# Point in the blocked down projection at which the residual tiles are allocated and loaded

A Trainium2 kernel in Tile, reviewed for correctness before it was run.

## The reference

~~~python
import jax
import jax.numpy as jnp
from jax import lax
import numpy as np
D_MODEL = 1024
BATCH = 1
SEQ = 1024
DEPTH = 2
CHUNK = 64
EPS = 1e-6
NEG_INF = -1e30
RET_HEADS = 4
RET_QK_DIM = 128
RET_V_DIM = 256
ATT_HEADS = 8
ATT_HEAD_DIM = 64
ATT_PAST_CHUNKS = 8
MAX_REL = 128
SGU_BLOCK = 128
SGU_GROUPS = 8
SGU_WIDTH = 2048
FFN_HIDDEN = 2816
CONV_WIDTH = 3
RET_QK_W = RET_HEADS * RET_QK_DIM
RET_V_W = RET_HEADS * RET_V_DIM
ATT_W = ATT_HEADS * ATT_HEAD_DIM
AB_IN_W = 2 * RET_QK_W + 2 * RET_V_W + 3 * ATT_W
AB_OUT_W = RET_V_W + ATT_W
N_EVEN = (DEPTH + 1) // 2
N_ODD = DEPTH // 2
kernel_name = "hybrid_retention_chunkattn_gmlp_convffn"
def rms_norm(x, g):
    xf = x.astype(jnp.float32)
    y = xf * lax.rsqrt(jnp.mean(xf * xf, axis=-1, keepdims=True) + EPS)
    return (y * g.astype(jnp.float32)).astype(x.dtype)
def layer_norm(x, g, b):
    xf = x.astype(jnp.float32)
    mu = jnp.mean(xf, axis=-1, keepdims=True)
    var = jnp.mean(jnp.square(xf - mu), axis=-1, keepdims=True)
    y = (xf - mu) * lax.rsqrt(var + EPS)
    return (y * g.astype(jnp.float32) + b.astype(jnp.float32)).astype(x.dtype)
def rotary(x, pos):
    half = x.shape[-1] // 2
    inv = 1.0 / (10000.0 ** jnp.linspace(0.0, 1.0, half, dtype=jnp.float32))
    ang = pos.astype(jnp.float32)[:, None] * inv[None, :]
    cos = jnp.cos(ang)[None, :, None, :]
    sin = jnp.sin(ang)[None, :, None, :]
    xf = x.astype(jnp.float32)
    x1, x2 = xf[..., :half], xf[..., half:]
    return jnp.concatenate([x1 * cos - x2 * sin, x1 * sin + x2 * cos], axis=-1)
def retention(q, k, v):
    B, T, H, dk = q.shape
    dv = v.shape[-1]
    nc = T // CHUNK
    f32 = jnp.float32
    log_g = jnp.log1p(-jnp.exp2(-5.0 - jnp.arange(H, dtype=f32)))
    qc = q.astype(f32).reshape(B, nc, CHUNK, H, dk)
    kc = (k.astype(f32) * dk ** -0.5).reshape(B, nc, CHUNK, H, dk)
    vc = v.astype(f32).reshape(B, nc, CHUNK, H, dv)
    idx = jnp.arange(CHUNK, dtype=f32)
    d_intra = jnp.exp(log_g[:, None, None] * jnp.abs(idx[:, None] - idx[None, :]))
    s = jnp.einsum('bnihd,bnjhd->bnhij', qc, kc) * d_intra
    o_intra = jnp.einsum('bnhij,bnjhe->bnihe', s, vc)
    k_dec = jnp.exp(log_g[None, :] * (CHUNK - 1 - idx)[:, None])
    q_dec = jnp.exp(log_g[None, :] * (idx + 1.0)[:, None])
    chunk_dec = jnp.exp(log_g * CHUNK)
    def step(state, inp):
        qn, kn, vn = inp
        o = jnp.einsum('bihd,bhde->bihe', qn * q_dec[None, :, :, None], state)
        state = state * chunk_dec[None, :, None, None] + jnp.einsum(
            'bjhd,bjhe->bhde', kn * k_dec[None, :, :, None], vn)
        return state, o
    init = jnp.zeros((B, H, dk, dv), f32)
    _, o_inter = lax.scan(step, init, (qc.swapaxes(0, 1), kc.swapaxes(0, 1), vc.swapaxes(0, 1)))
    o = o_intra + o_inter.swapaxes(0, 1)
    return o.reshape(B, T, H, dv)
def _chunk_attn_one_head(args):
    q, k, v, rel_bias = args
    B, T, d = q.shape
    nc = T // CHUNK
    nb = ATT_PAST_CHUNKS + 1
    qc = q.reshape(B, nc, CHUNK, d)
    pad = ((0, 0), (ATT_PAST_CHUNKS * CHUNK, 0), (0, 0))
    kp = jnp.pad(k, pad).reshape(B, nc + ATT_PAST_CHUNKS, CHUNK, d)
    vp = jnp.pad(v, pad).reshape(B, nc + ATT_PAST_CHUNKS, CHUNK, d)
    band_idx = jnp.arange(nc)[:, None] + jnp.arange(nb)[None, :]
    kb = kp[:, band_idx].reshape(B, nc, nb * CHUNK, d)
    vb = vp[:, band_idx].reshape(B, nc, nb * CHUNK, d)
    s = jnp.einsum('bnid,bnjd->bnij', qc, kb).astype(jnp.float32) * (d ** -0.5)
    qpos = jnp.arange(CHUNK) + ATT_PAST_CHUNKS * CHUNK
    kpos = jnp.arange(nb * CHUNK)
    rel = jnp.clip(qpos[:, None] - kpos[None, :], -MAX_REL, MAX_REL) + MAX_REL
    s = s + rel_bias.astype(jnp.float32)[rel][None, None]
    valid = jnp.repeat(band_idx >= ATT_PAST_CHUNKS, CHUNK, axis=1)
    s = jnp.where(valid[None, :, None, :], s, NEG_INF)
    p = jax.nn.softmax(s, axis=-1).astype(v.dtype)
    o = jnp.einsum('bnij,bnjd->bnid', p, vb)
    return o.reshape(B, T, d)
def chunk_rel_attention(q, k, v, rel_bias):
    o = lax.map(_chunk_attn_one_head,
                (q.transpose(2, 0, 1, 3), k.transpose(2, 0, 1, 3), v.transpose(2, 0, 1, 3), rel_bias))
    return o.transpose(1, 2, 0, 3)
def ab_mixer(h, w_in, w_out, rel_bias, pos):
    B, T, _ = h.shape
    z = h @ w_in
    splits = [RET_QK_W, 2 * RET_QK_W, 2 * RET_QK_W + RET_V_W, 2 * RET_QK_W + 2 * RET_V_W,
              2 * RET_QK_W + 2 * RET_V_W + ATT_W, 2 * RET_QK_W + 2 * RET_V_W + 2 * ATT_W]
    q_a, k_a, v_a, g_a, q_b, k_b, v_b = jnp.split(z, splits, axis=-1)
    q_a = rotary(q_a.reshape(B, T, RET_HEADS, RET_QK_DIM), pos)
    k_a = rotary(k_a.reshape(B, T, RET_HEADS, RET_QK_DIM), pos)
    r = retention(q_a, k_a, v_a.reshape(B, T, RET_HEADS, RET_V_DIM))
    mu = jnp.mean(r, axis=-1, keepdims=True)
    var = jnp.mean(jnp.square(r - mu), axis=-1, keepdims=True)
    r = ((r - mu) * lax.rsqrt(var + EPS)).reshape(B, T, RET_V_W)
    y_a = (jax.nn.silu(g_a.astype(jnp.float32)) * r).astype(h.dtype)
    y_b = chunk_rel_attention(q_b.reshape(B, T, ATT_HEADS, ATT_HEAD_DIM),
                              k_b.reshape(B, T, ATT_HEADS, ATT_HEAD_DIM),
                              v_b.reshape(B, T, ATT_HEADS, ATT_HEAD_DIM),
                              rel_bias).reshape(B, T, ATT_W)
    return jnp.concatenate([y_a, y_b.astype(h.dtype)], axis=-1) @ w_out
def sgu_mixer(h, w_in, ln_g, ln_b, w_s, b_s, w_out):
    B, T, _ = h.shape
    z = jax.nn.gelu(h @ w_in)
    u, v = jnp.split(z, 2, axis=-1)
    v = layer_norm(v, ln_g, ln_b)
    nb = T // SGU_BLOCK
    vg = v.reshape(B, nb, SGU_BLOCK, SGU_GROUPS, SGU_WIDTH // SGU_GROUPS)
    i = jnp.arange(SGU_BLOCK)
    mask = (i[None, :] // CHUNK) <= (i[:, None] // CHUNK)
    w = jnp.where(mask[None], w_s, jnp.zeros_like(w_s))
    mixed = jnp.einsum('gij,bnjgc->bnigc', w, vg) + b_s.T[None, None, :, :, None]
    y = u * mixed.reshape(B, T, SGU_WIDTH)
    return y @ w_out
def conv_ffn(h, w_up, conv_w, conv_b, w_down):
    z = h @ w_up
    c = z.shape[-1]
    z = lax.conv_general_dilated(z, conv_w[:, None, :].astype(z.dtype), window_strides=(1,),
                                 padding=[(CONV_WIDTH - 1, 0)],
                                 dimension_numbers=('NWC', 'WIO', 'NWC'),
                                 feature_group_count=c) + conv_b
    gate, up = jnp.split(z, 2, axis=-1)
    return (jax.nn.gelu(gate) * up) @ w_down
def setup_inputs(seed: int = 0) -> dict:
    key = jax.random.key(seed)
    ks = jax.random.split(key, 20)
    n = jax.random.normal
    f32 = jnp.float32
    nr = 2 * MAX_REL + 1
    return {
        "x": n(ks[0], (BATCH, SEQ, D_MODEL), f32),
        "attn_norm_g": 1.0 + 0.02 * n(ks[1], (DEPTH, D_MODEL), f32),
        "ffn_norm_g": 1.0 + 0.02 * n(ks[2], (DEPTH, D_MODEL), f32),
        "ab_w_in": n(ks[3], (N_EVEN, D_MODEL, AB_IN_W), f32) * D_MODEL ** -0.5,
        "ab_w_out": n(ks[4], (N_EVEN, AB_OUT_W, D_MODEL), f32) * AB_OUT_W ** -0.5,
        "ab_rel_bias": 0.1 * n(ks[5], (N_EVEN, ATT_HEADS, nr), f32),
        "c_w_in": n(ks[6], (N_ODD, D_MODEL, 2 * SGU_WIDTH), f32) * D_MODEL ** -0.5,
        "c_ln_g": 1.0 + 0.02 * n(ks[7], (N_ODD, SGU_WIDTH), f32),
        "c_ln_b": 0.02 * n(ks[8], (N_ODD, SGU_WIDTH), f32),
        "c_w_s": n(ks[9], (N_ODD, SGU_GROUPS, SGU_BLOCK, SGU_BLOCK), f32) * SGU_BLOCK ** -0.5,
        "c_b_s": 1.0 + 0.02 * n(ks[10], (N_ODD, SGU_GROUPS, SGU_BLOCK), f32),
        "c_w_out": n(ks[11], (N_ODD, SGU_WIDTH, D_MODEL), f32) * SGU_WIDTH ** -0.5,
        "ffn_w_up": n(ks[12], (DEPTH, D_MODEL, 2 * FFN_HIDDEN), f32) * D_MODEL ** -0.5,
        "ffn_conv_w": n(ks[13], (DEPTH, CONV_WIDTH, 2 * FFN_HIDDEN), f32) * CONV_WIDTH ** -0.5,
        "ffn_conv_b": 0.02 * n(ks[14], (DEPTH, 2 * FFN_HIDDEN), f32),
        "ffn_w_down": n(ks[15], (DEPTH, FFN_HIDDEN, D_MODEL), f32) * FFN_HIDDEN ** -0.5,
        "final_norm_g": 1.0 + 0.02 * n(ks[16], (D_MODEL,), f32),
    }
def reference(x, attn_norm_g, ffn_norm_g, ab_w_in, ab_w_out, ab_rel_bias, c_w_in, c_ln_g,
              c_ln_b, c_w_s, c_b_s, c_w_out, ffn_w_up, ffn_conv_w, ffn_conv_b, ffn_w_down,
              final_norm_g):
    h = x
    pos = jnp.arange(x.shape[1])
    for layer in range(DEPTH):
        hn = rms_norm(h, attn_norm_g[layer])
        i = layer // 2
        if layer % 2 == 0:
            h = h + ab_mixer(hn, ab_w_in[i], ab_w_out[i], ab_rel_bias[i], pos).astype(h.dtype)
        else:
            h = h + sgu_mixer(hn, c_w_in[i], c_ln_g[i], c_ln_b[i], c_w_s[i], c_b_s[i],
                              c_w_out[i]).astype(h.dtype)
        h = h + conv_ffn(rms_norm(h, ffn_norm_g[layer]), ffn_w_up[layer], ffn_conv_w[layer],
                         ffn_conv_b[layer], ffn_w_down[layer]).astype(h.dtype)
    return rms_norm(h, final_norm_g)
_first_inputs = setup_inputs
def setup_inputs(seed=0):
    import zlib
    import numpy as np
    out = dict(_first_inputs(seed))
    spreads = {}
    factors = {'ab_rel_bias': 8.0,
     'c_ln_g': 31.094,
     'c_ln_b': 31.494,
     'c_b_s': 27.528,
     'ffn_conv_b': 2.79,
     'final_norm_g': 8.143,
     'ffn_norm_g': 2.829}
    for name, (base, spread) in spreads.items():
        noise = np.random.default_rng([zlib.crc32(name.encode()), seed]).standard_normal(out[name].shape)
        drawn = base * np.exp(spread * noise) if base else spread * noise
        out[name] = jnp.asarray(drawn.astype(out[name].dtype))
    for name, factor in factors.items():
        out[name] = (out[name] * factor).astype(out[name].dtype)
    return out
_narrow_inputs = setup_inputs
def setup_inputs(seed=0):
    out = dict(_narrow_inputs(seed))
    wider = {'c_ln_g': 4.66, 'c_ln_b': 4.69, 'c_b_s': 4.69, 'final_norm_g': 3.2}
    for name, times in wider.items():
        mean = out[name].mean()
        out[name] = (mean + times * (out[name] - mean)).astype(out[name].dtype)
    return out
_drawn_inputs = setup_inputs
def setup_inputs(seed=0):
    import zlib
    import numpy as np
    out = dict(_drawn_inputs(seed))
    spreads = {}
    factors = {}
    for name, (base, spread) in spreads.items():
        noise = np.random.default_rng([zlib.crc32(name.encode()), seed]).standard_normal(out[name].shape)
        drawn = base * np.exp(spread * noise) if base else spread * noise
        out[name] = jnp.asarray(drawn.astype(out[name].dtype))
    for name, factor in factors.items():
        out[name] = (out[name] * factor).astype(out[name].dtype)
    return out
~~~

## The kernel before

This version deadlocked:

~~~text
DeadlockException: Deadlock detected!
Tile bb1_14514 (needed by I-14515, InstDMACopy from kernel.py::788) is waiting for a slot of tag 'bb' of pool 'sgu' (bufs=1); all of that tag's slots are held by bb0_14442.
Tile wT2_14704 (needed by I-14705, InstDMACopy from kernel.py::785) is waiting for a slot of tag 'wT' of pool 'sgu' (bufs=2); all of that tag's slots are held by wT0_14439, wT1_14511.
Tile bs2_14709 (needed by I-14710, InstDMACopy from kernel.py::790) is waiting for a slot of tag 'bs' of pool 'sgu' (bufs=2); all of that tag's slots are held by bs0_14444, bs1_14516.
Tile d0b111_10741 (needed by I-10895, InstDMACopy from kernel.py::522) is waiting for a slot of tag 'q8' of pool 'q' (bufs=1); all of that tag's slots are held by T3_1_0_7975.
Tile d0b112_10742 (needed by I-11035, InstDMACopy from kernel.py::522) is waiting for a slot of tag 'q9' of pool 'q' (bufs=1); all of that tag's slots are held by T3_1_1_7976.
Tile d0a220_10746 (needed by I-11102, InstDMACopy from kernel.py::525) is waiting for a slot of tag 'q7' of pool 'q' (bufs=1); all of that tag's slots are held by T2_1_1_7922.
Tile d0a221_10747 (needed by I-11252, InstDMACopy from kernel.py::525) is waiting for a slot of tag 'q10' of pool 'q' (bufs=1); all of that tag's slots are held by B22_1_0_8023.
Tile a0_20_10722 (needed by I-10865, InstActivation from kernel.py::696) is waiting for a slot of tag 'h2' of pool 'h' (bufs=1); all of that tag's slots are held by d0h2_10733.
[cut]
~~~

Parts that the change does not touch are left out, as marked.

~~~python
import math
from contextlib import ExitStack
import concourse.bass as bass
import concourse.tile as tile
from concourse import mybir
from concourse.masks import make_identity
from concourse._compat import with_exitstack
F32 = mybir.dt.float32
F32R = mybir.dt.float32r
AF = mybir.ActivationFunctionType
ALU = mybir.AluOpType
PSUM = bass.MemoryType.PSUM
P = 128
T = 1024
NT = T // P
D = 1024
KT = D // P
EPS = 1e-6
NEG = -1e30
RH = 4
NF = 22
NG = 8
UNIT = 2048
GAMMA = [1.0 - 2.0 ** (-5 - h) for h in range(RH)]
class Weights:
# ... lines 26 to 29 left out
    def _load(self):
        n = len(self.raws)
        if n < len(self.blocks):
            t = self.rp.tile([P, UNIT], F32, tag="raw", name=f"raw{n}")
# ... lines 34 to 38 left out
    def _split(self):
        n = len(self.splits)
        if n < len(self.blocks):
            raw = self.raws[n]
            s = self.sp.tile([P, 2, UNIT], F32R, tag="split", name=f"split{n}")
# ... lines 44 to 60 left out
def heads(ctx, tc, x, ab_in, gains, bias_t, rot, rmask, rdec, y_dram, ident, neghalf):
    nc = tc.nc
    PE, ACT, DVE, POOL = nc.tensor, nc.scalar, nc.vector, nc.gpsimd
    S = ctx.enter_context(tc.tile_pool(name="S", bufs=1))
    rawp = ctx.enter_context(tc.tile_pool(name="rawp", bufs=2))
    splp = ctx.enter_context(tc.tile_pool(name="splp", bufs=2))
    hnp = ctx.enter_context(tc.tile_pool(name="hnp", bufs=1))
    small = ctx.enter_context(tc.tile_pool(name="small", bufs=4))
    blocks = [ab_in[n] for n in range(18)]
    W = None
    def sub_lo(lo, full, hi):
        DVE.tensor_tensor(lo, full, hi.bitcast(F32), ALU.subtract)
    def rstd_of(src, mul, add, name):
        v = small.tile([P, 1], F32, tag="var", name=f"var_{name}")
        r = small.tile([P, 1], F32, tag="rstd", name=f"rstd_{name}")
# ... lines 76 to 78 left out
    def load_gain(n):
        gb = hnp.tile([P, D], F32, tag="gain", name=f"gain{n}")
        nc.sync.dma_start(gb, gains[n].partition_broadcast(P))
        return gb
    def norm_rows(src, gb, t, name):
        ss = small.tile([P, 1], F32, tag="ss", name=f"ss_{name}")
# ... lines 85 to 87 left out
    class Norm:
# ... lines 89 to 92 left out
        def rows(self, tt):
            t = hnp.tile([P, D], F32, tag=f"hn{tt % 2}", name=f"hn{self.n}_{tt}")
# ... lines 95 to 110 left out
    def feat_major(o, w, col, hi, lo, half, between=None):
        for kt in range(KT):
            if between is not None and kt == KT // 2:
                between()
            c = slice(kt * 256 + col, kt * 256 + col + P)
# ... lines 116 to 122 left out
    hi = S.tile([P, KT, T], F32R, tag="S0", name="hi_ab")
    lo = S.tile([P, KT, T], F32R, tag="S1", name="lo_ab")
    mix = S.tile([P, 8192], F32, tag="S2", name="mix")
# ... lines 126 to 130 left out
    with ExitStack() as es:
        ab = es.enter_context(tc.tile_pool(name="ab", bufs=1))
        ps = es.enter_context(tc.tile_pool(name="ab_ps", bufs=2, space=PSUM))
        def dpsum(name):
            return ps.tile([P, 512], F32, tag="d", name=name)
        def load_x(tt):
            nc.sync.dma_start(mix[:, tt * D:(tt + 1) * D], x[tt])
        rot_sb = ab.tile([P, 2, NT, 64], F32, name="rot_sb")
        dec_sb = ab.tile([P, 2 * RH], F32, name="dec_sb")
        with tc.manual_schedule(engines={DVE.engine, ACT.engine, nc.sync.engine}):
            load_x(0)
            norm = Norm(0, lambda tt: mix[:, tt * D:(tt + 1) * D], hi, lo,
                        lambda name: ps.tile([P, 512], F32, tag="m", name=name))
            W = Weights(nc, rawp, splp, blocks)
# ... lines 145 to 158 left out
        qp = ab.tile([P, NT, P], F32, name="qp")
        kp = ab.tile([P, NT, P], F32, name="kp")
# ... lines 161 to 170 left out
        def attention_steps(r):
            cur, probs, ptss = {}, {}, {}
            def head(e):
                own, other = slice(64 * e, 64 * e + 64), slice(64 - 64 * e, 128 - 64 * e)
                b = ab.tile([P, 640], F32, tag="bias", name=f"bias_{r}_{e}")
# ... lines 176 to 179 left out
                qs = ab.tile([P, T], F32R, tag="qs", name=f"qs_{r}_{e}")
                k2 = ab.tile([P, 2, T], F32R, tag="k2", name=f"k2_{r}_{e}")
# ... lines 182 to 184 left out
                for c in (slice(0, 512), slice(512, 1024)):
                    ql = ab.tile([P, 512], F32R, tag="ql", name=f"ql_{r}_{e}_{c.start}")
# ... lines 187 to 190 left out
            def soft(i):
# ... lines 192 to 197 left out
                sc = ps.tile([P, 2, 512], F32, tag="sc", bufs=1, name=f"sc_{r}_{g}_{e}")
# ... lines 199 to 203 left out
                pr = ab.tile([P, 640], F32, tag="pr", bufs=3, name=f"pr_{r}_{g}_{e}")
                mx = small.tile([P, 1], F32, tag="mx", name=f"mx_{r}_{g}_{e}")
                sm = small.tile([P, 1], F32, tag="sm", name=f"sm_{r}_{g}_{e}")
# ... lines 207 to 215 left out
            def turn(i):
                e, g = divmod(i, NT)
                pr, b0, nb = probs.pop(i)
                pt = ps.tile([P, 1024], F32, tag="pt", bufs=1, name=f"ptp_{r}_{g}_{e}")
                pts = ab.tile([P, 640], F32, tag="pts", bufs=2, name=f"pts_{r}_{g}_{e}")
# ... lines 221 to 224 left out
            def value(i):
# ... lines 226 to 229 left out
                o = ps.tile([P, 512], F32, tag="m", name=f"ob_{r}_{g}_{e}")
# ... lines 231 to 237 left out
            def step(n):
                for fn, lag in ((value, 3), (turn, 2), (soft, 0)):
                    if n >= lag and order[n - lag] not in ("head", None):
                        fn(order[n - lag])
                if order[n] == "head":
                    if n == 0:
                        yt = hnp.tile([P, T], F32, tag="hn0", name=f"ytb{r}")
# ... lines 245 to 247 left out
        def retention_steps(r):
            gam = GAMMA[r]
            qkT, sT, ys, st = {}, {}, {}, {}
            mask = ab.tile([P, P], F32, tag="mask", bufs=2, name=f"mask{r}")
            nc.sync.dma_start(mask, rmask[:, r, :])
            stage = []
            def a(b):
                p = ps.tile([P, 512], F32, tag="m", name=f"rt_{r}_{b}")
                PE.transpose(p[:, 0:P], qp[:, b, :], ident)
                PE.transpose(p[:, P:2 * P], kp[:, b, :], ident)
                qkT[b] = ab.tile([P, 2 * P], F32, tag="qkT", bufs=2, name=f"qkT_{r}_{b}")
                ACT.activation(qkT[b], p[:, :2 * P], AF.Copy)
            def s(b):
                p = ps.tile([P, 512], F32, tag="m", name=f"rs_{r}_{b}")
                PE.matmul(p[:, :P], qkT[b][:, P:2 * P], qkT[b][:, 0:P], start=True, stop=True)
                sT[b] = ab.tile([P, P], F32, tag="sT", bufs=2, name=f"sT_{r}_{b}")
                DVE.tensor_tensor(sT[b], p[:, :P], mask, ALU.mult)
            def o(b):
                p = ps.tile([P, 512], F32, tag="m", name=f"ro_{r}_{b}")
# ... lines 267 to 269 left out
                if b < NT - 1:
                    PE.matmul(p[:, 256:512], kp[:, b, :], va[:, b, :], start=True, stop=True)
                    st[b + 1] = ab.tile([P, 256], F32, tag="state", bufs=2, name=f"st_{r}_{b}")
# ... lines 273 to 276 left out
                bs_ = small.tile([P, 6], F32, tag="bn", name=f"bn_{r}_{b}")
                mv = small.tile([P, 2], F32, tag="mv", name=f"mv_{r}_{b}")
# ... lines 279 to 281 left out
                ys[b] = ab.tile([P, 256], F32, tag="yrow", bufs=2, name=f"yrow_{r}_{b}")
                DVE.scalar_tensor_tensor(ys[b], p[:, 0:256], mv[:, 0:1], sg[:, b, :], ALU.subtract, ALU.mult)
                DVE.tensor_scalar(ys[b], ys[b], rs, None, ALU.mult)
            def t(b):
                p = ps.tile([P, 512], F32, tag="m", name=f"ry_{r}_{b}")
# ... lines 287 to 289 left out
                if b % 4 == 0:
                    stage_ = hnp.tile([P, 2, 512], F32, tag="hn1", name=f"yst_{r}_{b}")
# ... lines 292 to 303 left out
                steps.append(step)
            return steps
        def rotary(p, tt, r):
            pv = p.rearrange("p (t c) -> p t c", t=2)
            cos, sin = rot_sb[:, 0, tt:tt + 2, :], rot_sb[:, 1, tt:tt + 2, :]
            for base, dst, dec in ((0, qp, dec_sb[:, r:r + 1]), (P, kp, dec_sb[:, RH + r:RH + r + 1])):
                x1, x2 = pv[:, :, base:base + 64], pv[:, :, base + 64:base + P]
                d1, d2 = dst[:, tt:tt + 2, 0:64], dst[:, tt:tt + 2, 64:P]
                tmp = ab.tile([P, 2, 2, 64], F32, tag="rtmp", bufs=1, name=f"rtmp_{r}_{tt}_{base}")
                DVE.scalar_tensor_tensor(d1, x1, dec, cos, ALU.mult, ALU.mult)
                DVE.scalar_tensor_tensor(tmp[:, 0], x2, dec, sin, ALU.mult, ALU.mult)
                DVE.scalar_tensor_tensor(d2, x1, dec, sin, ALU.mult, ALU.mult)
                DVE.scalar_tensor_tensor(tmp[:, 1], x2, dec, cos, ALU.mult, ALU.mult)
                DVE.tensor_tensor(d1, d1, tmp[:, 0], ALU.subtract)
                DVE.tensor_tensor(d2, d2, tmp[:, 1], ALU.add)
        def tok_unit(name, evac):
            w = W.next()
            for tt in range(0, NT, 2):
                run_pending()
                p = dpsum(f"{name}_{tt}")
                tok_major(p[:, 0:256], w, hi, lo, tt)
                run_pending()
                tok_major(p[:, 256:512], w, hi, lo, tt + 1)
                evac(p, tt)
        def pair_view(p):
            return p.rearrange("p (t c) -> p t c", t=2)
        def ev_v(p, tt):
            ACT.activation(vb[:, tt:tt + 2, :], pair_view(p), AF.Copy)
        def ev_g(p, tt):
            s_ = sg[:, tt:tt + 2, :]
            ACT.activation(s_, pair_view(p), AF.Tanh, scale=0.5)
            DVE.scalar_tensor_tensor(s_, s_, 1.0, pair_view(p), ALU.add, ALU.mult)
        def ev_va(p, tt):
            ACT.activation(va[:, tt:tt + 2, :], pair_view(p), AF.Copy)
        for r in range(RH):
            slots[0] = 20 if r % 2 == 0 else 12
            if r % 2 == 0:
                tok_unit(f"vb{r}", ev_v)
            w = W.next()
            for j in range(2):
                for hf in range(2):
                    run_pending()
                    p = dpsum(f"qk{r}_{j}_{hf}")
                    feat_major(p, w, j * P, hi, lo, hf, run_pending)
                    dst = (qb, kb)[j][:, hf * 512:hf * 512 + 512]
                    ACT.activation(dst, p, AF.Copy, scale=0.125 if j == 0 else 1.0)
            assert len(pending) <= 5
            pending.extend(attention_steps(r))
            slots[0] = 24 if r < RH - 1 else 20
            def ev_qk(p, tt, r=r):
                rotary(p, tt, r)
            tok_unit(f"ga{r}", ev_g)
            tok_unit(f"va{r}", ev_va)
            tok_unit(f"qka{r}", ev_qk)
            flush()
            pending.extend(retention_steps(r))
        flush()
class Slot:
    def __init__(self, loads, prep, mm, post=None, pieces=1):
        self.loads, self.prep, self.mm, self.post, self.pieces = loads, prep, mm, post, pieces
        self.pre = []
N_RAW, N_SPLIT = 7, 6
class Stage2:
    def __init__(self, ctx, tc, ident, neghalf, small, dram, gains):
        self.tc, self.nc = tc, tc.nc
        self.ident, self.neghalf, self.small, self.dram, self.gains = ident, neghalf, small, dram, gains
        def pool(name, bufs=1, **kw):
            return ctx.enter_context(tc.tile_pool(name=name, bufs=bufs, reuse_waits="tile", **kw))
        self.qp, self.hp, self.xp = pool("q"), pool("h"), pool("x")
        self.rp, self.scp, self.spp = pool("rp", N_RAW), pool("sc", 5), pool("sp", N_SPLIT)
        self.ps = pool("ps2", space=PSUM)
        self.raw_live = 0
    def q(self, i, name, dt=F32R):
        return self.qp.tile([P, 4, 512], dt, tag=f"q{i}", name=name)
    def hx(self, i, name):
        if i == 4:
            return self.xp.tile([P, 2, D], F32, tag="x", name=name)
        return self.hp.tile([P, 2, D], F32, tag=f"h{i}", name=name)
    def bank(self, i, name):
        return self.ps.tile([P, 512], F32, tag=f"b{i}", name=name)
    def load(self, src, name):
        self.raw_live += 1
        t = self.rp.tile([P, 512], F32, tag="rp", name=name)
        self.nc.sync.dma_start(t, src)
        return t
    def free(self, n=1):
        self.raw_live -= n
    def sum_(self, a, b, op, name, out=None):
        t = self.scp.tile([P, 512], F32, tag="sc", name=name) if out is None else out
        self.nc.vector.tensor_tensor(t, a, b, op)
        return t
    def split(self, src, name):
        s = self.spp.tile([P, 2, 512], F32R, tag="sp", name=name)
        self.nc.scalar.activation(s[:, 0, :], src, AF.Copy)
        self.nc.vector.tensor_tensor(s[:, 1, :], src, s[:, 0, :].bitcast(F32), ALU.subtract)
        return s
    def mm3(self, o, lh, ll, rh, rl, first, last):
        mm = self.nc.tensor.matmul
        mm(o, lh, rh, start=first, stop=False, skip_group_check=True)
        mm(o, lh, rl, start=False, stop=False, skip_group_check=True)
        mm(o, ll, rh, start=False, stop=last, skip_group_check=True)
    def acc(self, dst, src):
        self.nc.vector.tensor_tensor(dst, dst, src, ALU.add)
    def copy(self, dst, src):
        self.nc.scalar.activation(dst, src, AF.Copy)
    def run(self, slots):
        nl = np_ = held = 0
        for i, s in enumerate(slots):
            while True:
                if np_ < len(slots) and (np_ <= i or held + slots[np_].pieces <= N_SPLIT):
                    while nl <= np_:
                        slots[nl].loads()
                        nl += 1
                    slots[np_].prep()
                    held += slots[np_].pieces
                    np_ += 1
                elif nl < len(slots) and self.raw_live + 2 <= N_RAW:
                    slots[nl].loads()
                    nl += 1
                else:
                    break
            for f in s.pre:
                f()
            s.mm()
            held -= s.pieces
            if s.post is not None:
                s.post()
    BLOCKS = {"B11": 0, "B21": 2, "T1": 4, "T2": 6, "T3": 8, "B22": 10, "T4": 12}
    def begin_norm(self, n, h, spill):
        self.nn, self.h, self.spill = n, h, spill
        self.gb = self.spp.tile([P, D], F32, tag="sp", name=f"gain{n}")
        self.nc.sync.dma_start(self.gb, self.gains[n].partition_broadcast(P))
        self.hn, self.B = {}, {}
    def block(self, key):
        if key not in self.B:
            i = self.BLOCKS[key]
            self.B[key] = [self.q(i + j, f"{key}_{self.nn}_{j}") for j in range(2)]
        return self.B[key]
    def rstd(self, src, mul, add, name):
        v = self.small.tile([P, 1], F32, tag="var", name=f"var_{name}")
        r = self.small.tile([P, 1], F32, tag="rstd", name=f"rstd_{name}")
        self.nc.vector.tensor_scalar(v, src, mul, add, ALU.mult, ALU.add)
        self.nc.gpsimd.tensor_tensor(r, v, self.neghalf, ALU.pow)
        return r
    def norm_rows(self, src, dst, name):
        ss = self.small.tile([P, 1], F32, tag="ss", name=f"ss_{name}")
        self.nc.scalar.activation(dst, src, AF.Square, accum_out=ss)
        r = self.rstd(ss, 1.0 / D, EPS, name)
        self.nc.vector.scalar_tensor_tensor(dst, src, r, self.gb, ALU.mult, ALU.mult)
    def rows(self, tt):
        a, b = divmod(tt, 2)
        if b == 0:
            self.hn[a] = self.q(12 + a % 2, f"hn{self.nn}_{a}", F32)
        hn = self.hn[a].rearrange("p (b c) d -> p b (c d)", b=2)[:, b, :]
        self.norm_rows(self.h[a][:, b, :], hn, f"n{self.nn}_{tt}")
        if b == 1 and self.spill is not None:
            self.nc.gpsimd.dma_start(self.spill[2 * a:2 * a + 2].rearrange("t p d -> p t d"), self.h[a])
    def cols(self, tt):
        a, b = divmod(tt, 2)
        hn = self.hn[a].rearrange("p (b c) d -> p b (c d)", b=2)[:, b, :]
        x = self.h[a][:, b, :].rearrange("p (k t) -> p k t", k=KT)
        for hf in range(2):
            p = self.bank(6 + hf, f"nt{self.nn}_{tt}_{hf}")
            for k in range(4):
                self.nc.tensor.transpose(p[:, k * P:(k + 1) * P], hn[:, (hf * 4 + k) * P:(hf * 4 + k + 1) * P],
                                         self.ident)
            pv = p.rearrange("p (k t) -> p k t", k=4)
            if tt < 4:
                hi, lo = self.block("B11" if hf == 0 else "B21")
                c = slice(tt * P, tt * P + P)
                self.copy(hi[:, :, c], pv)
                self.nc.vector.tensor_tensor(lo[:, :, c], pv, hi[:, :, c].bitcast(F32), ALU.subtract)
            self.copy(x[:, hf * 4:hf * 4 + 4, :], pv)
    def sums(self, key, j):
        v = [t.rearrange("p b (k t) -> p b k t", k=KT) for t in (self.h[j], self.h[2 + j])]
        x11, x21, x12, x22 = v[0][:, :, 0:4], v[0][:, :, 4:8], v[1][:, :, 0:4], v[1][:, :, 4:8]
        out, a, b = {"T1": (x11, x12, x11), "T2": (x11, x22, x11), "T3": (x12, x22, x12),
                     "B22": (x22, None, None), "T4": (x21, x21, x11)}[key]
        hi, lo = self.block(key)
        for c in range(2):
            o = out[:, c]
            if a is not None:
                self.nc.vector.tensor_tensor(o, a[:, c], b[:, c], ALU.subtract)
            t = slice((2 * j + c) * P, (2 * j + c + 1) * P)
            self.copy(hi[:, :, t], o)
            self.nc.vector.tensor_tensor(lo[:, :, t], o, hi[:, :, t].bitcast(F32), ALU.subtract)
    def down(self, tag, pairs, y, w, h_src):
        n_p = len(pairs)
        st = {}
        h = [None] * 4
        def res(base, name):
            return [self.q(i, f"{tag}{name}{k}", F32) for k, i in enumerate(base[:-(-n_p // 4)])]
        def at(tiles, n):
            return tiles[n // 4][:, n % 4, :]
        def ysrc(n, i, j):
            f = pairs[n][j - 1]
            return y[f][:, (i - 1) * 512:i * 512]
        def wsrc(n, i, j):
            f = pairs[n][i - 1]
            return w[f][:, (j - 1) * 512:j * 512]
        def begin():
            for a in range(4):
                h[a] = self.hx(a, f"{tag}h{a}")
                self.nc.sync.dma_start(h[a], h_src[2 * a:2 * a + 2].rearrange("t p d -> p t d"))
            st["VS"] = res((0, 1, 2), "vs")
            st["b11"] = res((3, 8, 9), "b11")
            st["VT"] = res((4, 5, 6), "vt")
            st["a22"] = res((7, 10, 11), "a22")
        ld, pc = {}, {}
        order = ["P1", "P5", "P6", "P2", "P7", "P3", "P4"]
        side = {"P1": 0, "P6": 0, "P7": 0, "P4": 0, "P5": 4, "P2": 4, "P3": 4}
        banks = {}
        def loads(pr, n):
            def get(what, src):
                ld[pr, n, what] = self.load(src, f"{tag}{pr}{what}{n}")
            if pr == "P1":
                if n == 0:
                    begin()
                self.nc.sync.dma_start(at(st["b11"], n), wsrc(n, 1, 1))
                get("a", ysrc(n, 1, 1))
            elif pr == "P5":
                self.nc.sync.dma_start(at(st["a22"], n), ysrc(n, 2, 2))
                get("a", ysrc(n, 2, 1))
                get("b", wsrc(n, 1, 2))
            elif pr == "P6":
                get("a", ysrc(n, 1, 1))
                get("b", wsrc(n, 2, 2))
            elif pr == "P2":
                get("a", ysrc(n, 1, 2))
                get("b", wsrc(n, 2, 1))
            elif pr == "P3":
                get("a", ysrc(n, 1, 2))
                get("b", wsrc(n, 2, 2))
            elif pr == "P4":
                get("b", wsrc(n, 2, 1))
        def prep(pr, n):
            a, b = ld.pop((pr, n, "a"), None), ld.pop((pr, n, "b"), None)
            self.free((a is not None) + (b is not None))
            sub, add = ALU.subtract, ALU.add
            vs, vt, b11, a22 = (at(st[k], n) for k in ("VS", "VT", "b11", "a22"))
            nm = f"{tag}{pr}_{n}"
            if pr == "P1":
                s, t = a, b11
            elif pr == "P5":
                s, t = self.sum_(a, a22, add, "", vs), self.sum_(b, b11, sub, "", vt)
            elif pr == "P6":
                s, t = self.sum_(vs, a, sub, "", vs), self.sum_(b, vt, sub, "", vt)
            elif pr == "P2":
                s, t = a, b
            elif pr == "P7":
                s, t = self.sum_(a22, vs, sub, nm + "s"), self.sum_(vt, b11, sub, nm + "t")
            elif pr == "P3":
                s, t = self.sum_(a, vs, sub, "", vs), b
            else:
                s, t = a22, self.sum_(b, vt, sub, "", vt)
            pc[pr, n] = self.split(s, nm + "l"), self.split(t, nm + "r")
        def mm(pr, n):
            if n == 0 and pr not in ("P6", "P7", "P4"):
                for i in range(4):
                    banks[side[pr] + i] = self.bank(side[pr] + i, f"{tag}{pr}b{i}")
            s, t = pc.pop((pr, n))
            for i in range(4):
                c = slice(i * P, i * P + P)
                self.mm3(banks[side[pr] + i], s[:, 0, c], s[:, 1, c], t[:, 0], t[:, 1],
                         n == 0 and pr not in ("P6", "P7", "P4"), n == n_p - 1)
        where = {"P1": ((0, 0),), "P5": ((1, 1), (0, 1)), "P6": ((0, 1),), "P2": ((0, 0),), "P7": ((1, 1),),
                 "P3": ((0, 1),), "P4": ((1, 0),)}
        def add_h(pr, i):
            for th, dh in where[pr]:
                tt = 4 * th + i
                self.acc(h[tt // 2][:, tt % 2, dh * 512:dh * 512 + 512], banks[side[pr] + i])
        def post(pr, n):
            if n == n_p - 1 and pr != "P4":
                for i in range(4):
                    add_h(pr, i)
        slots = [Slot(lambda pr=pr, n=n: loads(pr, n), lambda pr=pr, n=n: prep(pr, n), lambda pr=pr, n=n: mm(pr, n),
                      lambda pr=pr, n=n: post(pr, n), pieces=2) for pr in order for n in range(n_p)]
        return slots, h, lambda i: add_h("P4", i)
    def turn(self, n, slots, n_p, h, add_last, spill, following):
        last = slots[-n_p:]
        last[0].pre.append(lambda: self.begin_norm(n, h, spill))
        for tt in range(4):
            last[min(n_p - 2, 1 + tt)].pre.append(lambda tt=tt: self.rows(tt))
            last[min(n_p - 1, 2 + tt)].pre.append(lambda tt=tt: self.cols(tt))
        def second():
            for i in range(4):
                add_last(i)
                self.rows(4 + i)
            for i in range(4):
                self.cols(4 + i)
        following[0].pre.append(second)
        return [lambda key=key: [self.sums(key, j) for j in range(2)] for key in ("T1", "T2", "T3", "B22", "T4")]
    UP_BANKS = {0: {"A": 4, "C": 5, "B": 0}, 1: {"A": 1, "C": 2, "B": 3}}
    UP_B = {"P1": "B11", "P2": "B21", "P3": "B22", "P4": "T4", "P5": "T1", "P6": "T2", "P7": "T3"}
    def up(self, tag, n_units, wsrc, zs, done):
        raw, s2, pc, bk, z = {}, {}, {}, {}, {}
        def loads(pr, u):
            for i in {"P1": (0,), "P5": (2, 3), "P2": (1,)}.get(pr, ()):
                raw[u, i] = self.load(wsrc(u)[:, i * 512:i * 512 + 512], f"{tag}w{u}_{i}")
        def prep(pr, u):
            nm = f"{tag}{pr}_{u}"
            sub = ALU.subtract
            if pr == "P1":
                src = raw[u, 0]
            elif pr == "P2":
                src = raw[u, 1]
            elif pr == "P5":
                src = s2[u] = self.sum_(raw[u, 2], raw[u, 3], ALU.add, nm)
                self.free()
            elif pr == "P6":
                src = s2[u] = self.sum_(s2[u], raw[u, 0], sub, nm)
                self.free()
            elif pr == "P7":
                src = self.sum_(raw[u, 3], s2[u], sub, nm)
            elif pr == "P3":
                src = self.sum_(raw[u, 1], s2[u], sub, nm)
                self.free()
            else:
                src = raw[u, 3]
                self.free()
            pc[pr, u] = self.split(src, nm + "l")
        chain = {"P1": "A", "P6": "A", "P7": "A", "P4": "A", "P5": "B", "P3": "B", "P2": "C"}
        def mm(pr, u):
            c = chain[pr]
            first = pr in ("P1", "P5", "P2")
            if first:
                bk[u, c] = self.bank(self.UP_BANKS[u % 2][c], f"{tag}{pr}b{u}")
            s = pc.pop((pr, u))
            bh, bl = self.B[self.UP_B[pr]]
            for k in range(4):
                f = slice(k * P, k * P + P)
                self.mm3(bk[u, c], s[:, 0, f], s[:, 1, f], bh[:, k], bl[:, k], first and k == 0, k == 3)
        def post(pr, u):
            if pr == "P1":
                z[u] = zs(u)
            t0, t1 = slice(0, 512), slice(512, T)
            j, t, how = {"P1": (0, t0, self.copy), "P2": (0, t0, self.acc), "P5": (1, t1, self.copy),
                         "P6": (0, t1, self.copy), "P3": (0, t1, self.acc), "P7": (1, t1, self.acc),
                         "P4": (1, t0, self.copy)}[pr]
            how(z[u][:, j, t], bk[u, chain[pr]])
            if pr in ("P3", "P4"):
                done(u, j, z[u])
        def slot(pr, u):
            return Slot(lambda: loads(pr, u), lambda: prep(pr, u), lambda: mm(pr, u), lambda: post(pr, u))
        order = [("P1", 0), ("P2", 0), ("P1", 1), ("P2", 1)]
        order += [(pr, u) for pr in ("P5", "P6", "P7", "P3") for u in range(2)] + [("P4", 0)]
        for u in range(2, n_units):
            order += [("P1", u), ("P5", u), ("P4", u - 1), ("P6", u), ("P2", u), ("P7", u), ("P3", u)]
        order.append(("P4", n_units - 1))
        return [slot(*x) for x in order], order
    def hook_sums(self, slots, sums, at):
        for f, i in zip(sums, at):
            slots[i].pre.append(f)
@with_exitstack
def trunk(ctx, tc, x, ab_in, ab_out, c_v, c_u, c_out, up, down, gains, conv, bias_t, ln_g, ln_b,
          w_st, b_s, rot, rmask, rdec, out):
    nc = tc.nc
    PE, ACT, DVE, POOL = nc.tensor, nc.scalar, nc.vector, nc.gpsimd
    const = ctx.enter_context(tc.tile_pool(name="const", bufs=1))
    dram = ctx.enter_context(tc.tile_pool(name="dram", bufs=1, space=bass.MemoryType.DRAM))
    ident = const.tile([P, P], F32, name="ident")
    make_identity(nc, ident)
    neghalf = const.tile([P, 1], F32, name="neghalf")
    DVE.memset(neghalf, -0.5)
    y_ab = dram.tile([12, P, T], F32, name="y_ab")
    heads(tc, x, ab_in, gains, bias_t, rot, rmask, rdec, y_ab, ident, neghalf)
    small = ctx.enter_context(tc.tile_pool(name="small2", bufs=2, reuse_waits="tile"))
    w = Stage2(ctx, tc, ident, neghalf, small, dram, gains)
    y_f = [dram.tile([NF, P, T], F32, name=f"y_f{i}") for i in range(2)]
    y_c = dram.tile([2 * NG, P, T], F32, name="y_c")
    v_dram = dram.tile([NT, P, 2048], F32, name="v_dram")
    h_dram = [dram.tile([NT, P, D], F32, name=f"h_dram{i}") for i in range(3)]
    cws = []
    for layer in range(2):
        cw = const2_tile(ctx, tc, [P, 2 * NF, 4], f"cw{layer}")
        POOL.dma_start(cw, conv[layer])
        cws.append(cw)
    ring = [4, 2, 3, 0, 1]
    def ffn_up(layer):
        a = {}
        at = [0]
        def take(name):
            t = w.hx(ring[at[0] % 5], name)
            at[0] += 1
            return t
        def zs(u):
            z = take(f"z{layer}_{u}")
            a[u] = take(f"a{layer}_{u}")
            return z
        def done(u, j, z):
            c = cws[layer][:, j * NF + u, :]
            o = a[u][:, j, :]
            ACT.activation(o, z[:, j, :], AF.Identity, bias=c[:, 3:4], scale=c[:, 2:3])
            DVE.scalar_tensor_tensor(o[:, 1:], z[:, j, :T - 1], c[:, 1:2], o[:, 1:], ALU.mult, ALU.add)
            DVE.scalar_tensor_tensor(o[:, 2:], z[:, j, :T - 2], c[:, 0:1], o[:, 2:], ALU.mult, ALU.add)
            if j == 0:
                ACT.activation(o, o, AF.Gelu_apprx_tanh)
            else:
                DVE.tensor_tensor(o, a[u][:, 0, :], o, ALU.mult)
                POOL.dma_start(y_f[layer][u], o)
        return w.up(f"u{layer}", NF, lambda u: up[layer, u], zs, done)
    def ffn_down(layer, src):
        return w.down(f"d{layer}", [(n, n + NF // 2) for n in range(NF // 2)], y_f[layer],
                      [down[layer, f] for f in range(NF)], src)
    def sgu():
        cp = ctx.enter_context(tc.tile_pool(name="sgu", bufs=1, reuse_waits="tile"))
        stats = cp.tile([P, NT, 4, 6], F32, name="stats")
        mv = cp.tile([P, NT, 2], F32, name="ln_mv")
        rs = cp.tile([P, NT], F32, name="ln_rs")
        lng = cp.tile([P, 2 * NG], F32, name="lng")
        POOL.dma_start(lng, ln_g)
        slots = []
        tags = iter([4, 2, 3, 0, 1, 2, 3, 0])
        def v_unit(u):
            A, B = (0, 4) if u == 0 else (4, 0)
            side = {"P1": A, "P6": A, "P7": A, "P4": A, "P5": B, "P3": B, "P2": B}
            raw, s1, s2, pc, bk, z = {}, {}, {}, {}, {}, {}
            need = {"P1": ("11",), "P2": ("12",), "P5": ("21", "22"), "P6": ("11",), "P3": ("12",),
                    "P7": ("11", "21"), "P4": ("22",)}
            def loads(pr, k):
                for q in need[pr]:
                    j, kh = int(q[0]) - 1, int(q[1]) - 1
                    raw[pr, k, q] = w.load(c_v[u, j, kh * 4 + k], f"v{u}{pr}{q}_{k}")
            def prep(pr, k):
                r = [raw.pop((pr, k, q)) for q in need[pr]]
                w.free(len(r))
                nm = f"v{u}{pr}_{k}"
                if pr == "P5":
                    src = s2[k] = w.sum_(r[0], r[1], ALU.add, nm)
                elif pr == "P6":
                    src = w.sum_(s2[k], r[0], ALU.subtract, nm, s2[k])
                elif pr == "P3":
                    src = w.sum_(r[0], s2[k], ALU.subtract, nm, s2[k])
                elif pr == "P7":
                    src = w.sum_(r[0], r[1], ALU.subtract, nm)
                else:
                    src = r[0]
                pc[pr, k] = w.split(src, nm + "l")
            def mm(pr, k):
                first = pr in ("P1", "P5", "P2")
                s = pc.pop((pr, k))
                bh, bl = w.B[w.UP_B[pr]]
                for i in range(4):
                    if first and k == 0:
                        bk[pr, i] = w.bank(side[pr] + i, f"v{u}{pr}b{i}")
                    o = bk[{"P6": "P1", "P7": "P1", "P4": "P1", "P3": "P5"}.get(pr, pr), i]
                    c = slice(i * P, i * P + P)
                    w.mm3(o, bh[:, k, c], bl[:, k, c], s[:, 0], s[:, 1], first and k == 0, k == 3)
            quarter = {"P1": ("11", w.copy), "P2": ("11", w.acc), "P5": ("22", w.copy), "P6": ("12", w.copy),
                       "P3": ("12", w.acc), "P7": ("22", w.acc), "P4": ("21", w.copy)}
            def post(pr, k):
                if k < 3:
                    return
                qn, how = quarter[pr]
                if qn not in z:
                    z[qn] = w.hx(next(tags), f"vz{u}_{qn}")
                zt = z[qn].rearrange("p a (b c) -> p (a b) c", b=2)
                for i in range(4):
                    how(zt[:, i, :], bk[{"P6": "P1", "P7": "P1", "P4": "P1", "P3": "P5"}.get(pr, pr), i])
                if pr in ("P2", "P3", "P7", "P4"):
                    j, th = int(qn[0]) - 1, int(qn[1]) - 1
# ... lines 765 to 772 left out
        v0, v1 = v_unit(0), v_unit(1)
        for pr, v in (("P1", v0), ("P2", v0), ("P5", v0), ("P6", v0), ("P3", v0), ("P7", v0), ("P1", v1), ("P4", v0),
                      ("P5", v1), ("P6", v1), ("P3", v1), ("P7", v1), ("P2", v1), ("P4", v1)):
            slots += v[pr]
# ... lines 777 to 782 left out
        def mix(g):
            wT = cp.tile([P, P], F32, tag="wT", bufs=2, name=f"wT{g}")
            POOL.dma_start(wT, w_st[g])
            DVE.memset(wT[64:P, 0:64], 0.0)
            bb = cp.tile([P, 256], F32, tag="bb", bufs=1, name=f"bb{g}")
            POOL.dma_start(bb, ln_b[g].partition_broadcast(P))
            bs = cp.tile([P, P], F32, tag="bs", bufs=2, name=f"bs{g}")
# ... lines 790 to 796 left out
            for ct in range(2):
# ... lines 798 to 800 left out
                e = cp.tile([P, P], F32, tag="e", bufs=2, name=f"e{g}_{ct}")
# ... lines 802 to 850 left out
def const2_tile(ctx, tc, shape, name):
    pool = ctx.enter_context(tc.tile_pool(name=name + "p", bufs=1, reuse_waits="tile"))
    return pool.tile(shape, F32, name=name)
# ... lines 854 to 905 left out
_ORDER = ["x", "ab_in", "ab_out", "c_v", "c_u", "c_out", "up", "down", "gains", "conv", "bias_t", "ln_g", "ln_b",
          "w_st", "b_s", "rot", "rmask", "rdec"]
def kernel(**inputs):
# ... lines 909 to 916 left out
    for name in _ORDER:
        arr = _np.ascontiguousarray(d[name])
        arrays[f"in_{name}_dram"] = arr
        args.append(nc.dram_tensor(f"in_{name}_dram", arr.shape, _mybir.dt.from_np(arr.dtype), kind="ExternalInput").ap())
    args.append(nc.dram_tensor("out_0_dram", (NT, P, D), F32, kind="ExternalOutput").ap())
# ... lines 922 to 926 left out
~~~

## The change

The down projection used to allocate and load its four residual tiles together with its first weight load. The load prefetcher can run that load while the preceding up projection is still producing activations in the same `h` slots. The change puts the residual loads in a separate `begin_h()` and calls it from the first `P1` matmul slot, so that the `h0` to `h3` tiles are claimed only after every earlier slot has been emitted. The `q` operand tiles keep their early setup in `begin()`.

~~~diff
--- before.py
+++ after.py
@@ -500,12 +500,13 @@
             return y[f][:, (i - 1) * 512:i * 512]
         def wsrc(n, i, j):
             f = pairs[n][i - 1]
             return w[f][:, (j - 1) * 512:j * 512]
-        def begin():
+        def begin_h():
             for a in range(4):
                 h[a] = self.hx(a, f"{tag}h{a}")
                 self.nc.sync.dma_start(h[a], h_src[2 * a:2 * a + 2].rearrange("t p d -> p t d"))
+        def begin():
             st["VS"] = res((0, 1, 2), "vs")
             st["b11"] = res((3, 8, 9), "b11")
             st["VT"] = res((4, 5, 6), "vt")
             st["a22"] = res((7, 10, 11), "a22")
@@ -557,8 +558,10 @@
             else:
                 s, t = a22, self.sum_(b, vt, sub, "", vt)
             pc[pr, n] = self.split(s, nm + "l"), self.split(t, nm + "r")
         def mm(pr, n):
+            if n == 0 and pr == "P1":
+                begin_h()
             if n == 0 and pr not in ("P6", "P7", "P4"):
                 for i in range(4):
                     banks[side[pr] + i] = self.bank(side[pr] + i, f"{tag}{pr}b{i}")
             s, t = pc.pop((pr, n))
~~~

## The check

The check is the build for the chip, then a run in the instruction-level simulator with its race detector on. The run must end, and the outputs must be finite and agree with the reference within bounds. The ways it can end:

A. it passes
B. a data race: two accesses to the same memory (SBUF, PSUM or DRAM) that nothing orders, a PSUM bank conflict among them
C. a semaphore race: a wait that different increments can meet, or an increment or clear that is not ordered with a wait and can change what the wait sees
D. deadlock or hang: instructions wait on each other for ever, whether the build finds the cycle, the simulator stops, or the run times out
E. NaN or inf turns up in an output or on the way
F. wrong values: finite, but they differ from the reference by more than the check allows
G. a read of memory that was never written or still holds another tile's data, or an access out of bounds
H. the build refuses the kernel: no space, an operand or instruction that the hardware rules do not allow, or a check of the builder such as low-precision accumulation
I. the chip stops the program with an error

## The review, before the run

**The reported cycle.** `ffn_up` takes `z` and `a` tiles from `ring = [4, 2, 3, 0, 1]`, two per unit. `z0_20` is index 40 (tag `x`), `a0_20` is 41 (`h2`), `z0_21` is 42 (`h3`) and `a0_21` is 43 (`h0`). `a0_20` is first written in `done(20, 0)`, after `P3` of unit 20.

The load guard is `self.raw_live + 2 <= N_RAW` with 7 raw slots. Once `P3(20)` is prepared, only `raw[20,3]` of unit 20 is live. With `P1(21)`, `P5(21)` and `P2(21)` loaded as well the count is 5, and 5+2 still admits the down projection's `P1(0)`. The old `begin()` therefore wrote `d0h2` ahead of `a0_20`. The down projection needs `y_f` from those units, which closes the cycle.

**After the change.** `begin_h()` runs in `mm("P1", 0)`. `run` calls `s.mm()` strictly in slot order, so the `mm` and `post` of every earlier slot in that list are already emitted, including `done(21, 1)`. First writes on `h0`, `h2` and `h3` are now in order: ring tile, then residual tile. The ring tiles are released by convolution work and `POOL.dma_start(y_f[layer][u], o)`, neither of which needs the residual. The cycle is gone for layer 0 and, by the same structure, for layer 1.

**Users of `h`.** The first is `add_h` in `post("P1", n_p - 1)`, after `mm("P1", 0)`. `begin_norm` receives the same list object and runs in the last `P4` slots. No read sees `None` or an unloaded tile. The source `h_src` is spilled in `rows` well before it is read.

**`q` tiles still prefetched early.** `b11` uses q3, q8 and q9; `a22` uses q7, q10 and q11. These wait for `B21`, `T3`, `T2` and `B22`, whose last readers are the unit 21 matmuls. All up loads precede the down loads in `rp` order, and all up splits precede the down splits in `sp` order. No up work therefore waits on a slot that a prefetched down tile holds. The `q` lines in the old report follow from `z` and `a` being stuck.

**Prefetched DRAM reads.** Eight `P1` loads run before the last `done`; they read `y_f[0..7]`, written much earlier. `y_f[21]` is first read by `P5(10)`, 21 slots into the down list.

**PSUM.** `P1` takes banks 0–3 after unit 21 (banks 1, 2, 3) and unit 20 (4, 5, 0) are evacuated in code order. `P5` takes 4–7. `cols` uses 6 and 7 after the `P3` evacuation. Unchanged and safe.

**`sp` slots and the gain tile.** The gain tile takes one of six `sp` slots until `second`. Each down slot needs two pieces, so five remaining slots still let `P4` advance.

**Next transition, down to `v_unit`.** `next(tags)` is called in post order: v0 gets x, h2, h3; v1's `11` gets h0; v0's `21` gets h1; v1 then gets h2, h3, h0. The last h0 tile follows v1's `P2`, which is the last accumulation into the earlier h0 tile. No cycle found.

**Numerics.** The up recurrences check out: T1 = B12−B11, T2 = B22−T1, T3 = B22−B12, and P4 uses B21−T2 with a plus sign. The down sums match the same scheme. The edit changes no arithmetic.

**Least trusted place.** The tail of `sgu()` and the final section are partly hidden. The old build never scheduled most of that work, so a second slot cycle could sit there. The `bb`, `wT` and `bs` waits in the old report look like prefetches blocked behind an unfinished `mix(0)`. The third down projection also benefits from the later residual claim.

Chances: A 0.62, B 0.04, C 0.01, D 0.20, E 0.02, F 0.05, G 0.03, H 0.02, I 0.01.

Forecast: A.

## The result

The version gave wrong values.

~~~text
output 0 (1, 1024, 1024): relative error 6.598e-01 (under 2e-2 is asked for); farthest at (0, 297, 603): 19.89702796936035 for -33.53361129760742
~~~

## The repair

A later version passed the same check. Against the failing version:

~~~diff
--- before.py
+++ after.py
@@ -450,20 +450,20 @@
         self.nc.scalar.activation(dst, src, AF.Square, accum_out=ss)
         r = self.rstd(ss, 1.0 / D, EPS, name)
         self.nc.vector.scalar_tensor_tensor(dst, src, r, self.gb, ALU.mult, ALU.mult)
     def rows(self, tt):
         a, b = divmod(tt, 2)
         if b == 0:
             self.hn[a] = self.q(12 + a % 2, f"hn{self.nn}_{a}", F32)
         hn = self.hn[a].rearrange("p (b c) d -> p b (c d)", b=2)[:, b, :]
         self.norm_rows(self.h[a][:, b, :], hn, f"n{self.nn}_{tt}")
-        if b == 1 and self.spill is not None:
-            self.nc.gpsimd.dma_start(self.spill[2 * a:2 * a + 2].rearrange("t p d -> p t d"), self.h[a])
+        if self.spill is not None:
+            self.nc.gpsimd.dma_start(self.spill[tt], self.h[a][:, b, :])
     def cols(self, tt):
         a, b = divmod(tt, 2)
         hn = self.hn[a].rearrange("p (b c) d -> p b (c d)", b=2)[:, b, :]
         x = self.h[a][:, b, :].rearrange("p (k t) -> p k t", k=KT)
         for hf in range(2):
             p = self.bank(6 + hf, f"nt{self.nn}_{tt}_{hf}")
             for k in range(4):
                 self.nc.tensor.transpose(p[:, k * P:(k + 1) * P], hn[:, (hf * 4 + k) * P:(hf * 4 + k + 1) * P],
                                          self.ident)
~~~

## Why

The wrong values come from the spill of the residual in `rows`, not from the lines the change moved. `rows` writes the residual to DRAM only on the odd row block of a pair, and then writes both blocks: `if b == 1 and self.spill is not None:` followed by a DMA from the whole of `self.h[a]`. `cols` reuses the same memory. It takes `x = self.h[a][:, b, :].rearrange("p (k t) -> p k t", k=KT)` and ends each half with `self.copy(x[:, hf * 4:hf * 4 + 4, :], pv)`. That replaces residual block `tt` with its normalised, gained and transposed rows.

The order of the two is set in `turn`. For `tt` in 0..3, `rows(tt)` is appended to `last[min(n_p - 2, 1 + tt)].pre` and `cols(tt)` to `last[min(n_p - 1, 2 + tt)].pre`. With the FFN's `n_p` of 11, the hooks run like this:

- Slot 1: `rows(0)`, no spill because `b` is 0.
- Slot 2: `cols(0)`, appended in the trip `tt=0`, then `rows(1)`, appended in the trip `tt=1`.
- Slot 3: `cols(1)`, then `rows(2)`.
- Slot 4: `cols(2)`, then `rows(3)`.
- Slot 5: `cols(3)`.

`run` calls `for f in s.pre:` in list order. So `rows(1)` spills `h[0]` after `cols(0)` has overwritten `h[0][:, 0, :]`, and `rows(3)` spills `h[1]` after `cols(2)` has overwritten `h[1][:, 0, :]`. Blocks 1 and 3 are still intact when they are spilled. Blocks 4 to 7 are safe too: `second` runs all four `rows` before any `cols`.

The DMA is correctly ordered after the copies in code order, so there is no race to report. It simply stores the wrong contents. The next down projection loads them as its residual through `h_src` and adds its products to them. The damaged tokens are 0–127 (block 0) and 256–383 (block 2).

The farthest element, (0, 297, 603), fits this. Token 297 lies in block 2, at row 41. After the first layer's attention, tokens mix only inside a 128-token SGU block, or through the convolution, which looks back two tokens. The damage therefore stays almost wholly in two of eight blocks. If the reported figure is a ratio of norms, a quarter of the rows being nearly unrelated to the reference would give about 0.5 × 1.41 = 0.71. The tool shows 6.598e-01.

The change touched none of this. The spill lines are the same in the deadlocked version, which never reached a value check. Moving the residual loads into `begin_h()` let the build end and exposed the fault.

The repair drops the `b == 1` condition and spills each block on its own: `self.nc.gpsimd.dma_start(self.spill[tt], self.h[a][:, b, :])`. `rows(tt)` is always emitted before `cols(tt)`, so each block is read for the spill before it is overwritten. The block is also final by then. Blocks 0 to 3 get their last addition in the `post` of `P3`, before any `P4` slot, and `second` calls `add_last(i)` before `rows(4 + i)`. This cures the fault. The diff holds no other lines, so `begin_h()` stays in the version that passed.

The evidence does not give errors per block. Nor does it show which calls of `turn` pass a spill target, since the call sites are left out.

## On a chip

The same wrong values would be expected on a chip, because the spill DMA is ordered after the copies and stores bytes they have already replaced, with no error raised. This rests on the code's order of reads and writes; no chip run is shown.

## The review in hindsight

The review's slot analysis of the deadlock held: the build ended and the run produced values.

The miss is in the sentence "The source `h_src` is spilled in `rows` well before it is read." It checked when the spill happens relative to its reader. It assumed without checking that `h[a]` still held the residual at that moment. `cols` writes through a view of `self.h[a][:, b, :]`, and the DMA in `rows` takes both halves when `b == 1`.

Listing the hooks in `turn` would have shown the fault: slot 2 of `last` holds `cols(0)` and then `rows(1)`. The review looked at `cols` only for its PSUM banks.

"The edit changes no arithmetic" is true, but it says nothing about a version whose predecessor had only deadlocked. The review applied that doubt to `sgu()` and the hidden tail, and to further slot cycles, when printed code such as `turn` was equally unproven for values.

## What to carry to other kernels

When a change removes a build-time deadlock, treat all the code as never yet checked for values, including lines the diff leaves alone. Where a tile is overwritten in place piece by piece, list the hooks in the order they run, and check that every whole-tile read that needs the old contents comes before the first piece is replaced. Dependency tracking keeps such a read in code order, so a read placed too late gives wrong numbers and no race report.
